# Modulated, normalised block with four projected mixer branches and output projection

A Trainium2 kernel in Tile, and a series of changes to it. Each change is traced through the code, then its result is given.

The kernel normalises rows of x, scales and shifts them by modulation sums, and projects them with matmuls whose operands are split into a high and a low part, `uh`/`ul` and `wh`/`wl`. `startup` loads the x tiles, forms the scale sums of four groups from `wmr` tiles, builds the sixteen `U[0, k]` pairs and computes two raw gate tiles, which `keep_gate` stores in `gpk[0]`. Two halves then run units of four branches, woven together by Python generators, and an output projection follows. Tile orders data accesses and hands out slots per tag; `inorder`, `behind` and `issue_after` add order between chosen instructions. The pools and tags that the changes press on are `io` with 20 buffers, `uh` and `ul` with 16 each, `ip` with 3 and `z` with 2.

## The inputs

The reference program's inputs, by name, type and shape:

~~~text
x_prompt: float32 [1, 1024, 2048]
x_sample: float32 [1, 32, 2048]
cache_k: float32 [1, 1, 2048, 8, 64]
cache_v: float32 [1, 1, 2048, 8, 64]
state_conv_a: float32 [1, 1, 3, 1024]
state_ssm: float32 [1, 1, 8, 64, 128]
state_conv_c: float32 [1, 1, 3, 512]
state_mlstm_c: float32 [1, 1, 4, 128, 128]
state_mlstm_n: float32 [1, 1, 4, 128]
state_mlstm_m: float32 [1, 1, 4]
state_conv_d: float32 [1, 1, 30, 512]
c_prompt: float32 [1, 2048]
c_sample: float32 [1, 2048]
w_mod: float32 [1, 2048, 6144]
b_mod: float32 [1, 6144]
w_in: float32 [1, 2048, 6160]
conv_a_w: float32 [1, 4, 1024]
conv_a_b: float32 [1, 1024]
dt_bias: float32 [1, 8]
a_log: float32 [1, 8]
d_skip: float32 [1, 8]
norm_a_w: float32 [1, 512]
conv_c_w: float32 [1, 4, 512]
conv_c_b: float32 [1, 512]
wq_c: float32 [1, 4, 128, 128]
wk_c: float32 [1, 4, 128, 128]
wv_c: float32 [1, 4, 128, 128]
ig_bias: float32 [1, 4]
fg_bias: float32 [1, 4]
norm_c_w: float32 [1, 512]
skip_c: float32 [1, 512]
conv_d_w: float32 [1, 31, 512]
conv_d_b: float32 [1, 512]
ln_d_g: float32 [1, 512]
ln_d_b: float32 [1, 512]
w_out: float32 [1, 2048, 2048]
ln_g: float32 [1, 2048]
ln_b: float32 [1, 2048]
~~~

## The kernel

This version passes the check below. Parts that the changes do not touch are left out, as marked.

~~~python
import concourse.bass as bass
import concourse.tile as tile
from concourse import mybir
from concourse._compat import with_exitstack
from concourse.masks import make_identity
F32 = mybir.dt.float32
F32R = mybir.dt.float32r
AF = mybir.ActivationFunctionType
ALU = mybir.AluOpType
PSUM = bass.MemoryType.PSUM
DRAM = bass.MemoryType.DRAM
P = 128
D = 2048
KD = D // P
SMP = 32
PAST = 2048
EPS = 1e-5
ALPHA = 2.0 ** 0.25
QSCALE = 0.125
KSCALE = 128.0 ** -0.5
CLAMP = 80.0
_CST = {}
# ... lines 23 to 31 left out
NCST = _n
T_ZA, T_XA, T_BA, T_CA = 0, 4, 8, 10
T_Q, T_K, T_V, T_G = 12, 16, 20, 24
T_XC, T_ZC = 28, 32
T_AD, T_BD, T_GD = 36, 40, 44
ORDER = (
# ... lines 38 to 47 left out
SLOT = 608
@with_exitstack
def step_kernel(ctx, tc, xp, xs, cst, wmss, wmg, bgate, win, wsm, wout, lng, lnb, ck, cv,
# ... lines 51 to 54 left out
    cp = ctx.enter_context(tc.tile_pool(name="cp", bufs=1))
    up = ctx.enter_context(tc.tile_pool(name="up", bufs=KD))
    wp = ctx.enter_context(tc.tile_pool(name="wp", bufs=3))
    io = ctx.enter_context(tc.tile_pool(name="io", bufs=20))
    wk = ctx.enter_context(tc.tile_pool(name="wk", bufs=13))
    sp = ctx.enter_context(tc.tile_pool(name="sp", bufs=2))
    dp = ctx.enter_context(tc.tile_pool(name="dp", bufs=1, space=DRAM))
    ps_ip = ctx.enter_context(tc.tile_pool(name="ps_ip", bufs=3, space=PSUM))
    ps_z = ctx.enter_context(tc.tile_pool(name="ps_z", bufs=2, space=PSUM))
    ps_s = ctx.enter_context(tc.tile_pool(name="ps_s", bufs=2, space=PSUM))
    ps_a = ctx.enter_context(tc.tile_pool(name="ps_a", bufs=1, space=PSUM))
    uid = [0]
    def nm(s):
        uid[0] += 1
        return f"{s}_{uid[0]}"
    def IO(s="io"):
        return io.tile([P, SLOT], F32, tag="io", name=nm(s))
    def WK(s="wk", shape=None):
        return wk.tile(shape or [P, SLOT], F32, tag="wk", name=nm(s))
    def ZT(s="z"):
        return ps_z.tile([P, 512], F32, tag="z", name=nm(s))
    def ST(s="s"):
        return ps_s.tile([P, 512], F32, tag="s", name=nm(s))
    def AT(s="a"):
        return ps_a.tile([P, 512], F32, tag="a", name=nm(s))
    def SM(w, s="sm", bufs=2, tag=None):
        return sp.tile([P, w], F32, tag=tag or f"sm_{s}", name=nm(s), bufs=bufs)
    def g4(ap, n):
        return ap.rearrange("p (a b) -> p a b", a=n)
    V = nc.vector
    A = nc.scalar
    G = nc.gpsimd
    T = nc.tensor
    cs = cp.tile([P, NCST], F32, name="cs")
    nc.sync.dma_start(cs, cst)
    def C(name, i=0, n=1):
        o, w = _CST[name]
        return cs[:, o + i:o + i + n]
    ident = cp.tile([P, P], F32, name="ident")
    make_identity(nc, ident)
    ones = cp.tile([P, P], F32, name="ones")
    G.memset(ones, 1.0)
    tri = cp.tile([P, P], F32, name="tri")
    G.affine_select(out=tri, in_=ones, pattern=[[1, P]], compare_op=ALU.is_ge, fill=0.0,
                    base=0, channel_multiplier=-1)
    eps = cp.tile([P, 1], F32, name="eps")
    G.memset(eps, EPS)
    mhalf = cp.tile([P, 1], F32, name="mhalf")
    G.memset(mhalf, -0.5)
    sel1 = cp.tile([P, 64], F32, name="sel1")
    sel2 = cp.tile([P, 64], F32, name="sel2")
    tmpsel = cp.tile([P, 64], F32, name="tmpsel")
# ... lines 107 to 112 left out
    sgn = cp.tile([P, 1], F32, name="sgn")
    G.memset(sgn, 1.0)
    G.memset(sgn[32:64, :], -1.0)
    sbias = cp.tile([P, 1], F32, name="sbias")
    G.tensor_tensor(sbias, C("rb"), sgn, op=ALU.mult)
    mulc = cp.tile([P, 1], F32, name="mulc")
# ... lines 119 to 121 left out
    cpad = cp.tile([P, 2 * KD + 30], F32, name="cpad")
    V.memset(cpad[:, 2 * KD:], 0.0)
    V.tensor_copy(cpad[:, 0:2 * KD], C("cT", 0, 32))
    sel2c = cp.tile([P, 2], F32, name="sel2c")
    G.tensor_tensor(sel2c, ident[:, 0:2], ident[:, 32:34], op=ALU.add)
    G.tensor_tensor(sel2c, sel2c, ident[:, 64:66], op=ALU.add)
    G.tensor_tensor(sel2c, sel2c, ident[:, 96:98], op=ALU.add)
    mhi = cp.tile([6, 1], F32, name="mhi")
    mlo = cp.tile([6, 1], F32, name="mlo")
# ... lines 131 to 133 left out
    sel64 = cp.tile([P, 64], F32, name="sel64")
    G.tensor_tensor(sel64, ident[:, 0:64], ident[:, 64:128], op=ALU.add)
    shiftH = cp.tile([P, KD, 2], F32R, name="shiftH")
    shiftL = cp.tile([P, KD, 2], F32R, name="shiftL")
    biasT = cp.tile([P, 49, 2], F32, name="biasT")
    scale1 = cp.tile([P, KD, 2], F32, name="scale1")
    ca_car = cp.tile([P, 8, 3], F32, name="ca_car")
    cc_car = cp.tile([P, 4, 3], F32, name="cc_car")
    cd_car = cp.tile([P, 4, 30], F32, name="cd_car")
    cas_o = cp.tile([P, 8, 3], F32, name="cas_o")
    ccs_o = cp.tile([P, 4, 3], F32, name="ccs_o")
    cds_o = cp.tile([P, 4, 30], F32, name="cds_o")
    hstate = [cp.tile([P, 256], F32, name=f"hst{g}") for g in range(2)]
    cnst = [cp.tile([P, 130], F32, name=f"cn{h}") for h in range(4)]
    mcar = cp.tile([64, 1], F32, name="mcar")
    ksc = dp.tile([4, P, 512], F32, name="ksc")
    vsc = dp.tile([4, P, 512], F32, name="vsc")
    ysc = [dp.tile([KD, P, 544], F32, name=f"ysc{h}") for h in range(2)]
    gsc = dp.tile([2, D], F32, name="gsc")
    usc = dp.tile([KD, P, 512], F32, name="usc")
    gpk = [dp.tile([4, P, 544], F32, name=f"gpk{h}") for h in range(2)]
    def behind(ins, other):
        if other is not None:
            tc.add_manual_dep(ins.ins, other.ins.name, mybir.DependencyInfo(
                mybir.DependencyClass.NoSync, mybir.DependencyReason.DATA), reason="order")
        return ins
    inorder = tc.keep_in_program_order
    begun = [None]
    def mod_sum(o, kq, ws):
        for i in (3, 0, 1, 2):
            c0 = 2 * (4 * kq + i)
            yield T.matmul(o[32 * i:32 * i + 32], cpad[:, c0:c0 + 32], ws[i][:, 0:512], start=(kq == 0),
                           stop=(kq == 3), skip_group_check=True)
    def mod_group(g, part):
        o = ZT("mod")
        for kq in range(4):
            ws = []
            for i in range(4):
                wr = IO("wmr")
                nc.sync.dma_start(wr[:, 0:512], wmss[g, 4 * kq + i, part])
                ws.append(wr)
                if i < 3:
                    yield 1
            with tc.high_priority():
                after = None
                for mm in mod_sum(o, kq, ws):
                    after = behind(mm, after)
            yield 1
        mod_columns(g, part, o, lambda i: i)
    def mod_columns(g, part, o, pin):
        pc = ST("modc")
        mr = WK("mr")
        V.tensor_copy(mr[:, 0:512], o)
        for j in range(4):
            pin(T.matmul(pc[:, 2 * j:2 * j + 2], mr[:, j * P:(j + 1) * P], sel2c, start=True, stop=True))
        ks = slice(4 * g, 4 * g + 4)
        if part == 1:
            V.scalar_tensor_tensor(scale1[:, ks, :], g4(pc[:, 0:8], 4), 1.0,
                                   C("bmod", 16 + 4 * g, 4).to_broadcast([P, 4, 2]), op0=ALU.add, op1=ALU.add)
        else:
            sh = SM(8, "shf")
            V.tensor_tensor(g4(sh, 4), g4(pc[:, 0:8], 4), C("bmod", 4 * g, 4).to_broadcast([P, 4, 2]), op=ALU.add)
            V.tensor_copy(shiftH[:, ks, :], g4(sh, 4))
            V.tensor_tensor(shiftL[:, ks, :], g4(sh, 4), shiftH[:, ks, :].bitcast(F32), op=ALU.subtract)
            for k in range(4 * g, 4 * g + 4):
                shift_columns(0, k)
    def load_norm(src, rows, keep):
        tiles = []
        for q in range(4):
            if keep and q < 3:
                t = up.tile([P, 546], F32, tag=("uh", "ul")[(len(keep) + q) % 2], name=nm("x"))
            else:
                t = (IO if keep else WK)("x")
            d = nc.sync.dma_start(t[:rows, 0:512], src[:, q * 512:(q + 1) * 512])
            if keep:
                inorder(d)
            tiles.append(t)
        st = SM(24, "bst", 3)
        for q in range(4):
            V.bn_stats(st[:rows, q * 6:(q + 1) * 6], tiles[q][:rows, 0:512])
        mv = SM(2, "bmv", 10)
        V.bn_aggr(mv[:rows], st[:rows])
        rs = SM(1, "brs", 10)
        A.activation(rs[:rows], mv[:rows, 1:2], AF.Sqrt, bias=eps[:rows])
        V.reciprocal(rs[:rows], rs[:rows])
        if keep:
            nb = SM(1, "bnb", 3)
            V.scalar_tensor_tensor(nb[:rows], mv[:rows, 0:1], -1.0, rs[:rows], op0=ALU.mult, op1=ALU.mult)
            for q in range(4):
                A.activation(tiles[q][:rows, 0:512], tiles[q][:rows, 0:512], AF.Identity, bias=nb[:rows],
                             scale=rs[:rows])
        return tiles, mv, rs
    U = {}
    def new_u(h, k):
        U[h, k] = (up.tile([P, 546], F32R, tag="uh", name=nm("uh")), up.tile([P, 546], F32R, tag="ul", name=nm("ul")))
        return U[h, k]
    def shift_columns(h, k):
        uh, ul = U[h, k]
        G.tensor_copy(uh[:, 0:2], shiftH[:, k, :].bitcast(F32))
        G.tensor_copy(ul[:, 0:2], shiftL[:, k, :].bitcast(F32))
    def build_u0(xts, k):
        uh, ul = new_u(0, k)
        uf = WK("uf")
        q, o = divmod(k, 4)
        pt = ST("xt")
        for t in range(4):
            inorder(T.transpose(pt[:, t * P:(t + 1) * P], xts[t][0][q][:, o * P:(o + 1) * P], ident))
        pt2 = AT("xt2")
        inorder(T.transpose(pt2[:, 0:SMP], xts[4][0][q][0:SMP, o * P:(o + 1) * P], ident[0:SMP, 0:SMP]))
        for pp, n, c0, j in ((pt, 512, 0, 0), (pt2, SMP, 512, 1)):
            A.activation(uf[:, c0:c0 + n], pp[:, 0:n], AF.Copy, scale=scale1[:, k, j:j + 1])
        V.tensor_copy(uh[:, 2:546], uf[:, 0:544])
        return (G.tensor_tensor(ul[:, 514:546], uf[:, 512:544], uh[:, 514:546].bitcast(F32), op=ALU.subtract),
                V.tensor_tensor(ul[:, 2:514], uf[:, 0:512], uh[:, 2:514].bitcast(F32), op=ALU.subtract))
    def prepare_u1(sts, k):
        xk = WK("xk")
        x4 = g4(xk[:, 0:512], 4)
        nc.sync.dma_start(x4, xp[512:, k * P:(k + 1) * P].rearrange("(t r) c -> r t c", r=P))
        for t in range(4):
            V.tensor_scalar(x4[:, t, :], x4[:, t, :], sts[t][1][:, 0:1], sts[t][2], op0=ALU.subtract, op1=ALU.mult)
        yield 1
        pt = ST("xt")
        for t in range(4):
            T.transpose(pt[:, t * P:(t + 1) * P], x4[:, t, :], ident)
        uf = WK("uf")
        A.activation(uf[:, 0:512], pt, AF.Copy, scale=scale1[:, k, 0:1])
        nc.sync.dma_start(usc[k], uf[:, 0:512])
    def build_u1(k):
        with tc.high_priority():
            uf = WK("uf")
            nc.sync.dma_start(uf[:, 0:512], usc[k])
            uh, ul = new_u(1, k)
            A.copy(uh[:, 2:514], uf[:, 0:512])
            V.tensor_tensor(ul[:, 2:514], uf[:, 0:512], uh[:, 2:514].bitcast(F32), op=ALU.subtract)
            shift_columns(1, k)
    def split_w(src, shape, pool=None):
        wr = wp.tile(shape, F32, tag="wr", name=nm("wr"), bufs=2)
        nc.sync.dma_start(wr, src)
        p, th, tl = (pool, "io", "io") if pool else (wp, "wh", "wl")
        wh = p.tile(shape, F32R, tag=th, name=nm("wh"))
        wl = p.tile(shape, F32R, tag=tl, name=nm("wl"))
        A.copy(wh, wr)
        V.tensor_tensor(wl, wr, wh.bitcast(F32), op=ALU.subtract)
        return wh, wl, wr
    def spans(h, shift):
        if h == 0:
            return ((0, 0, 2, 274), (274, 272, 0, 272)) if shift else ((2, 0, 0, 272), (274, 272, 0, 272))
        return ((0, 0, 2, 258), (258, 256, 0, 256)) if shift else ((2, 0, 0, 512),)
    def col_tile(h, tid, shift=None):
        if shift is None:
            shift = h == 0
        src = win[tid]
        with tc.high_priority():
            w = [split_w(src[:, q * 1024:(q + 1) * 1024].rearrange("p (a b) -> p a b", a=8), [P, 8, P])
                 for q in range(2)]
        res = []
        sp_ = spans(h, shift)
        for i, (c0, t0, o, n) in enumerate(sp_):
            pt = ps_ip.tile([P, 512], F32, tag="ip", name=nm("ip"))
            for k in range(KD):
                uh, ul = U[h, k]
                wh, wl, _ = w[k // 8]
                T.matmul(pt[:, 0:n], wh[:, k % 8, :], uh[:, c0:c0 + n], start=(k == 0), stop=False)
                T.matmul(pt[:, 0:n], wh[:, k % 8, :], ul[:, c0:c0 + n], start=False, stop=False)
                T.matmul(pt[:, 0:n], wl[:, k % 8, :], uh[:, c0:c0 + n], start=False, stop=(k == KD - 1))
                if (i, k) == ((0, KD - 1) if len(sp_) > 1 else (0, 7)):
                    yield 1
            if o:
                with tc.high_priority():
                    V.tensor_copy(biasT[:, tid, :], pt[:, 0:o])
            res.append((pt[:, o:n], t0, n - o))
        return res
    def evac(res, fn, tid, gap=0, base=0):
        with tc.high_priority():
            for pt, t0, n in res:
                m = min(n, 512 - t0)
                fn(base + t0, pt[:, 0:m], biasT[:, tid, 0:1])
                if n > m:
                    fn(base + 512 + gap, pt[:, m:n], biasT[:, tid, 1:2])
    def act_to(dst, func):
        def fn(o, p, b):
            A.activation(dst[:, o:o + p.shape[1]], p, func, bias=b)
        return fn
    def dve_to(dst):
        def fn(o, p, b):
            V.tensor_scalar(dst[:, o:o + p.shape[1]], p, b, None, op0=ALU.add)
        return fn
    R = {}
    def narrow(h):
        w = 544 if h == 0 else 512
        wb, hi = [], []
        with tc.high_priority():
            for q in range(2):
                wr = wp.tile([P, 8, P], F32, tag="wr", name=nm("wr"), bufs=2)
                nc.sync.dma_start(wr, wsm[:, q * 1024:(q + 1) * 1024].rearrange("p (a b) -> p a b", a=8))
                b_ = wp.tile([P, 8, P], F32R, tag="wh", name=nm("wb"))
                h_ = wp.tile([P, 8, P], F32R, tag="wl", name=nm("whi"))
                A.copy(b_, wr)
                V.tensor_copy(h_, wr)
                for c in (16, 48, 80):
                    V.tensor_tensor(b_[:, :, c:c + 8], wr[:, :, c:c + 8], h_[:, :, c:c + 8].bitcast(F32),
                                    op=ALU.subtract)
                    V.tensor_scalar(h_[:, :, c:c + 8], wr[:, :, c:c + 8], 0.0, None, op0=ALU.mult)
                wb.append(b_)
                hi.append(h_)
        raw = WK("raw")
        res = []
        for c0, t0, o, n in spans(h, h == 0):
            pt = ps_ip.tile([P, 512], F32, tag="ip", name=nm("ipn"))
# ... lines 343 to 388 left out
        bm = sp.tile([64, 5, 130], F32, tag="bm", name=nm("bm"), bufs=1)
# ... lines 390 to 405 left out
        acd = dp.tile([8, 544], F32, name=f"acd{h}")
        bmd = dp.tile([4, nch, 130], F32, name=f"bmd{h}")
# ... lines 408 to 410 left out
        col = sp.tile([P, 5, 32], F32, tag="col", name=nm("col"), bufs=2)
# ... lines 412 to 423 left out
    mprev0 = cp.tile([64, 1], F32, name="mprev0")
    def conv_in(h, tap, car, st, j):
        t = IO("cin")
        if h == 0:
            V.memset(t[:, 0:tap - 1], 0.0)
            V.tensor_copy(t[:, tap - 1 + 512:2 * (tap - 1) + 512], st)
        else:
            V.tensor_copy(t[:, 0:tap - 1], car[:, j, :])
        return t
    def conv_run(h, t, tap, wname, j, bname):
        acc = IO("cv")
        n = 512 if h == 1 else 512 + tap - 1 + SMP
        V.tensor_scalar(acc[:, 0:n], t[:, 0:n], C(wname, j * tap), C(bname, j), op0=ALU.mult, op1=ALU.add)
        for i in range(1, tap):
            V.scalar_tensor_tensor(acc[:, 0:n], t[:, i:i + n], C(wname, j * tap + i), acc[:, 0:n],
                                   op0=ALU.mult, op1=ALU.add)
        return acc
    def conv_keep(h, t, tap, car, so, j):
        p = tap - 1
        G.tensor_copy(car[:, j, :], t[:, 512:512 + p])
        if h == 0:
            G.tensor_copy(so[:, j, :], t[:, 512 + p + SMP:512 + 2 * p + SMP])
    YA = {}
    def a_unit(h, g):
# ... lines 448 to 471 left out
        H = hstate[g]
        nch = 5 if h == 0 else 4
        def weights(c, n, cc):
# ... lines 475 to 491 left out
            bt = sp.tile([P, P], F32, tag="bt", name=nm("bt"))
# ... lines 493 to 495 left out
            gt = sp.tile([P, P], F32, tag="gt", name=nm("gt"))
            V.tensor_tensor(gt[0:n, 0:n], pg[0:n, 0:n], tri[0:n, 0:n], op=ALU.mult)
            L = WK("L", [P, 4, P])
# ... lines 499 to 510 left out
        def outputs(c, n, cc, L, xd, bt, el, ce):
            first = h == 0 and c == 0
            Hc = H
            if c == 4:
                Hc = sp.tile([P, 256], F32, tag="hs", name=nm("hs"), bufs=1)
# ... lines 516 to 558 left out
        YA[h, g] = yg
    def rsq(dst, src, scale):
        A.activation(dst, src, AF.Sqrt, bias=eps, scale=scale)
        V.reciprocal(dst, dst)
    def add4(tiles, n):
        s = WK("sum")
        G.tensor_tensor(s[:, 0:n], tiles[0][:, 0:n], tiles[1][:, 0:n], op=ALU.add)
        G.tensor_tensor(s[:, 0:n], s[:, 0:n], tiles[2][:, 0:n], op=ALU.add)
        G.tensor_tensor(s[:, 0:n], s[:, 0:n], tiles[3][:, 0:n], op=ALU.add)
        return s
    def sum_channels(s, n):
        out = []
        for c0 in range(0, n, 512):
            m = min(512, n - c0)
            pt = ST("sum")
            T.matmul(pt[:, 0:m], ones, s[:, c0:c0 + m], start=True, stop=True)
            out.append((pt, c0, m))
        return out
    def put_y(h, row, t, gap):
        nc.sync.dma_start(ysc[h][row, :, 0:512], t[:, 0:512])
        if h == 0:
            nc.sync.dma_start(ysc[h][row, :, 512:544], t[:, 512 + gap:544 + gap])
    def a_finish(h):
# ... lines 582 to 584 left out
        for t in ys:
            s = WK("sq")
            A.activation(s[:, 0:n], t[:, 0:n], AF.Square)
            sq.append(s)
        su = add4(sq, n)
        yield 1
        rs = WK("rs")
        for pt, c0, m in sum_channels(su, n):
            rsq(rs[:, c0:c0 + m], pt[:, 0:m], 1.0 / 512)
        yield 1
        for j, t in enumerate(ys):
            V.scalar_tensor_tensor(t[:, 0:n], t[:, 0:n], C("naw", j), rs[:, 0:n], op0=ALU.mult, op1=ALU.mult)
            put_y(h, j, t, 3)
    def stick(z, rows, nk, diag, carry):
        s = WK("s")
        kp = WK("kp")
        A.activation(s[0:rows, 0:nk], z, AF.Sigmoid, scale=QSCALE)
        A.activation(kp[0:rows, 0:nk], z, AF.Sigmoid, scale=-QSCALE)
        if diag is not None:
            diag(s, kp)
        pr = WK("pr")
        init = 1.0
        if carry is not None:
            A.copy(pr[0:rows, nk:nk + 1], carry[0:rows, 0:1])
            init = carry[0:rows, 0:1]
        V.tensor_tensor_scan(pr[0:rows, 0:nk][:, ::-1], kp[0:rows, 0:nk][:, ::-1], kp[0:rows, 0:nk][:, ::-1],
                             initial=init, op0=ALU.mult, op1=ALU.bypass)
        m = nk - 1 if carry is None else nk
        V.tensor_tensor(s[0:rows, 0:m], s[0:rows, 0:m], pr[0:rows, 1:m + 1], op=ALU.mult)
        return s, pr
    SQ = {}
    def parts(t, name, n=512):
        th = io.tile([P, 512], F32R, tag="io", name=nm(name + "h"))
        tl = io.tile([P, 512], F32R, tag="io", name=nm(name + "l"))
        A.copy(th, t[:, 0:n])
        V.tensor_tensor(tl, t[:, 0:n], th.bitcast(F32), op=ALU.subtract)
        return th, tl
    def products(out, x, y, start, stop):
        T.matmul(out, x[0], y[0], start=start, stop=False)
        T.matmul(out, x[0], y[1], start=False, stop=False)
        T.matmul(out, x[1], y[0], start=False, stop=stop)
    def b_gate(p):
        res = yield from col_tile(0, T_G + p, False)
        keep_gate(p, res)
        yield 2
    def keep_gate(p, res):
        t = WK("graw")
        with tc.high_priority():
            for pt, t0, n in res:
                A.copy(t[:, t0:t0 + n], pt)
        nc.sync.dma_start(gpk[0][p], t[:, 0:544])
    def b_unit(h, p):
        n = 544 if h == 0 else 512
        tt = {}
        for name, tid in (("q", T_Q + p), ("k", T_K + p), ("v", T_V + p)):
            res = yield from col_tile(h, tid)
            t = IO(name)
            evac(res, act_to(t, AF.Identity) if name == "q" else dve_to(t), tid)
            tt[name] = t
            yield 2 if (h, name) == (0, "v") else 1
        if h == 1:
            res = yield from col_tile(h, T_G + p, True)
            gs = WK("g")
            evac(res, act_to(gs, AF.Silu), T_G + p)
# ... lines 649 to 654 left out
        for t in range(4):
            T.transpose(pv[:, t * P:(t + 1) * P], v[:, t * P:(t + 1) * P], ident)
        vt = IO("vt")
        V.tensor_copy(vt[:, 0:512], pv)
        nc.sync.dma_start(
            o_vp[h * 512:(h + 1) * 512, p * P:(p + 1) * P].rearrange("(t r) c -> r t c", r=P),
            g4(vt[:, 0:512], 4))
        if h == 0:
# ... lines 663 to 665 left out
            pv2 = ST("pv2")
            T.transpose(pv2[0:SMP, 0:P], v[:, 512:544], ident)
            vs = sp.tile([SMP, P], F32, tag="vs", name=nm("vs"), bufs=4)
            V.tensor_copy(vs, pv2[0:SMP, 0:P])
            nc.sync.dma_start(o_vs[:, p * P:(p + 1) * P], vs)
            gq = p // 2
            if p % 2 == 0:
                SQ[gq] = []
            qb = sp.tile([P, SMP], F32, tag="qb", name=nm("qb"), bufs=2)
            G.tensor_copy(qb, q[:, 512:544])
            ks = sp.tile([P, SMP], F32, tag="ks", name=nm("ks"), bufs=4)
            G.tensor_copy(ks, k[:, 512:544])
            SQ[gq].append((qb, ks, vs))
        if h == 1:
            prev_ = []
            for src in (ksc, vsc):
                t = (WK if src is ksc else IO)("prev")
                nc.sync.dma_start(t[:, 0:512], src[p])
                prev_.append(parts(t, "prev") if src is ksc else t)
        yield 1
        def front(i, st, kk, m, dg):
            def diag(s, kp):
                b = slice(i * P, (i + 1) * P)
                G.affine_select(out=s[:, b], in_=s[:, b], pattern=[[-1, P]], compare_op=ALU.is_gt,
                                fill=0.0, base=0, channel_multiplier=1)
                G.affine_select(out=kp[:, b], in_=kp[:, b], pattern=[[-1, P]], compare_op=ALU.is_gt,
                                fill=1.0, base=0, channel_multiplier=1)
            w = []
            for j in range(2):
                d = slice(64 * j, 64 * j + 64)
                z = ZT("z")
                products(z[:, 0:max(m, 256)], [t[d, i * P:(i + 1) * P] for t in qs],
                         [t[d, 0:max(m, 256)] for t in kk], True, True)
                wj, st[j] = stick(z[:, 0:m], P, m, diag if dg else None, st[j])
                w.append(wj)
            return w
        def turned(w, m):
            wts = []
            for b0 in range(0, m // P, 2):
                nb = min(2, m // P - b0)
                c = slice(0, 2 * nb * P)
                pw = ST("wt")
# ... lines 708 to 747 left out
    def b_sample(gq):
# ... lines 749 to 751 left out
        def diag(s, kp):
            for b in range(4):
                r = slice(32 * b, 32 * b + 32)
                G.affine_select(out=s[r, 0:SMP], in_=s[r, 0:SMP], pattern=[[-1, SMP]], compare_op=ALU.is_gt,
                                fill=0.0, base=0, channel_multiplier=1)
                G.affine_select(out=kp[r, 0:SMP], in_=kp[r, 0:SMP], pattern=[[-1, SMP]], compare_op=ALU.is_gt,
                                fill=1.0, base=0, channel_multiplier=1)
# ... lines 759 to 800 left out
        ys = sp.tile([P, 64], F32, tag="ysb", name=nm("ysb"), bufs=1)
# ... lines 802 to 804 left out
        yt = sp.tile([64, P], F32, tag="ysc", name=nm("ysc"), bufs=1)
# ... lines 806 to 809 left out
    def c_unit(h, hd):
# ... lines 811 to 844 left out
        if h == 0:
            v1s = sp.tile([SMP, 130], F32, tag="v1s", name=nm("v1s"), bufs=1)
# ... lines 847 to 850 left out
            bms = sp.tile([P, 1, 130], F32, tag="bms", name=nm("bms"), bufs=1)
# ... lines 852 to 855 left out
        def back(hn, o, L):
            ph = ST("ph")
            T.transpose(ph[:, 0:L], hn[0:L], ident[0:L, 0:L])
            A.copy(hT[:, o:o + L], ph[:, 0:L])
        todo = None
        for cf, nn, v1t, bmt in lists:
            L = P if cf < 4 else SMP
# ... lines 863 to 867 left out
            W = WK("W", [P, 4, P])
# ... lines 869 to 894 left out
            if cf == 4:
                CN = sp.tile([P, 130], F32, tag="cns", name=nm("cns"), bufs=1)
                nc.sync.dma_start(CN[:, 0:128], mcT[:, hd * P:(hd + 1) * P])
                V.tensor_copy(CN[:, 128:129], C("mn", hd))
            else:
                CN = cnst[hd]
            yield 1
            for c in range(nn):
# ... lines 903 to 929 left out
                hn = sp.tile([P, P], F32, tag="hn", name=nm("hn"))
# ... lines 931 to 950 left out
    YD = {}
# ... lines 952 to 958 left out
        def mul(o, p, b):
            c = slice(o, o + p.shape[1])
            V.scalar_tensor_tensor(t[:, c], p, b, sb[:, c], op0=ALU.add, op1=ALU.mult)
# ... lines 962 to 973 left out
    def d_gate(h, j):
        res = yield from col_tile(h, T_GD + j)
        gd = IO("gd")
        evac(res, act_to(gd, AF.Silu), T_GD + j, gap=30)
        if h == 0:
            V.memset(gd[:, 512:542], 0.0)
        YD[h, j].append(gd)
        yield 2
# ... lines 982 to 1028 left out
    Y, YS, OST, VAL = {}, {}, {}, {}
    def load_y(h, k):
# ... lines 1031 to 1040 left out
        yh = up.tile([P, 546], F32R, tag="uh", name=nm("yh"))
        yl = up.tile([P, 546], F32R, tag="ul", name=nm("yl"))
        A.copy(yh[:, 0:n], yf[:, 0:n])
        V.tensor_tensor(yl[:, 0:n], yf[:, 0:n], yh[:, 0:n].bitcast(F32), op=ALU.subtract)
        if h == 0:
            if k == 0:
                YS[0] = io.tile([P, KD, SMP], F32, tag="io", name=nm("ys2"))
            G.tensor_copy(YS[0][:, k, :], yf[:, 512:544])
        Y[h, k] = (yh, yl)
    def row_norm(st, m):
        mv = sp.tile([P, 2], F32, tag="omv", name=nm("omv"), bufs=5)
        V.bn_aggr(mv[0:m], st[0:m])
        rs = sp.tile([P, 2], F32, tag="ors", name=nm("ors"), bufs=5)
        A.activation(rs[0:m, 0:1], mv[0:m, 1:2], AF.Sqrt, bias=eps[0:m])
        V.reciprocal(rs[0:m, 0:1], rs[0:m, 0:1])
        V.scalar_tensor_tensor(rs[0:m, 1:2], mv[0:m, 0:1], -1.0, rs[0:m, 0:1], op0=ALU.mult, op1=ALU.mult)
        return rs
    def out_proj(h):
        for t in range(5 if h == 0 else 4):
            OST[h, t] = sp.tile([P, 24], F32, tag="ost", name=nm("ost"), bufs=9)
        blocks = [(b * 512, 512) for b in range(4)] if h == 0 else [
            (0, 512), (512, 512), (1024, 512), (1536, 256), (1792, 256)]
        for c0, w in blocks:
# ... lines 1064 to 1071 left out
            acc = [ps_ip.tile([P, 512], F32, tag="ip", name=nm("op")) for _ in range(3)] + [ZT("op")]
            if h == 0:
                accs = AT("ops")
            def weights(k0, n, pool=None):
                src = wout[b, k0 // 4, :, :].rearrange("p (a b) -> p a b", a=4)[:, k0 % 4:k0 % 4 + n, o:o + w]
                with tc.high_priority():
                    wh, wl, wr = split_w(src, [P, n, w], pool)
                    if h == 0:
                        sample(k0, wr)
                return [(k0 + i, wh[:, i, :], wl[:, i, :]) for i in range(n)]
            def sample(k0, wr):
                after = None
                for i in range(4):
                    k, x = k0 + i // 2, i % 2
                    mm = T.matmul(accs[32 * i:32 * i + 32, 0:256], YS[0][:, k, :], wr[:, i // 2, x * 256:(x + 1) * 256],
                                  start=(k0 == 0), stop=(k0 == KD - 2), skip_group_check=True)
                    after = behind(mm, after)
            def product(t, ws, first, last):
                c = slice(t * P, (t + 1) * P)
                for i, (k, wh, wl) in enumerate(ws):
                    yh, yl = Y[h, k]
                    T.matmul(acc[t][:, 0:w], yh[:, c], wh, start=(first and i == 0), stop=False)
                    T.matmul(acc[t][:, 0:w], yh[:, c], wl, start=False, stop=False)
                    T.matmul(acc[t][:, 0:w], yl[:, c], wh, start=False, stop=(last and i == len(ws) - 1))
# ... lines 1096 to 1158 left out
    GL = []
    def prepare1():
        for b in range(4):
# ... lines 1162 to 1167 left out
            hi = wk.tile([P, SLOT], F32R, tag="wk", name=nm("ghi"))
            A.copy(hi[0:6, 0:512], x[0:6, 0:512])
            V.tensor_tensor(x[0:6, 0:512], x[0:6, 0:512], hi[0:6, 0:512].bitcast(F32), op=ALU.subtract)
            V.tensor_scalar(x[0:6, 0:512], x[0:6, 0:512], mlo[0:6], None, op0=ALU.mult)
            V.scalar_tensor_tensor(hi[0:6, 0:512], hi[0:6, 0:512].bitcast(F32), mhi[0:6], x[0:6, 0:512],
                                   op0=ALU.mult, op1=ALU.add)
            GL.append(hi)
    def finish1(t):
        rs = row_norm(OST[1, t], P)
        m2 = sp.tile([P, 6], F32, tag="m2", name=nm("m2"), bufs=2)
        mh = sp.tile([P, 1], F32R, tag="mh", name=nm("mh"), bufs=2)
        G.memset(m2, 1.0)
        A.copy(mh, rs[:, 1:2])
        m23 = g4(m2, 2)
        V.tensor_copy(m23[:, :, 0], mh.bitcast(F32).to_broadcast([P, 2]))
        V.tensor_tensor(m23[:, :, 1], rs[:, 1:2].to_broadcast([P, 2]), mh.bitcast(F32).to_broadcast([P, 2]),
                        op=ALU.subtract)
        pt = ST("pm2")
        T.transpose(pt[0:6, 0:P], m2, ident)
        m2t = sp.tile([6, P], F32R, tag="m2t", name=nm("m2t"), bufs=2)
        A.copy(m2t, pt[0:6, 0:P])
        for b in range(4):
            pf = AT("pf") if b % 2 else ST("pf")
            T.matmul(pf, m2t, GL[b][0:6, 0:512], start=True, stop=True)
            val = VAL[1, t, b][:, 0:512]
            V.scalar_tensor_tensor(val, val, rs[:, 0:1], pf, op0=ALU.mult, op1=ALU.add)
            nc.sync.dma_start(o_yp[512 + t * P:512 + (t + 1) * P, b * 512:(b + 1) * 512], val)
    rsc = dp.tile([5 * P, D], F32, name="rsc")
    def startup():
        xts = [load_norm(xp[t * P:(t + 1) * P, :], P, "ab"[:1 + t % 2]) for t in range(4)]
        xts.append(load_norm(xs, SMP, "a"))
        w = [[], []]
        sp_ = spans(0, False)
        acc = [[ps_ip.tile([P, 512], F32, tag="ip", name=nm("ip")) for _ in range(2)],
               [ps_ip.tile([P, 512], F32, tag="ip", name=nm("ip")), ZT("ip")]]
        def load_weights(x, q):
            src = win[T_G + x][:, q * 1024:(q + 1) * 1024].rearrange("p (a b) -> p a b", a=8)
            wr = wp.tile([P, 8, P], F32, tag="wr", name=nm("wr"), bufs=2)
            inorder(nc.sync.dma_start(wr, src))
            if (x, q) != (1, 1):
                wh = wp.tile([P, 8, P], F32R, tag="wh", name=nm("wh"))
                wl = wp.tile([P, 8, P], F32R, tag="wl", name=nm("wl"))
                A.copy(wh, wr)
                V.tensor_tensor(wl, wr, wh.bitcast(F32), op=ALU.subtract)
                w[x].extend((wh[:, i, :], wl[:, i, :]) for i in range(8))
                return
            for c in range(2):
                wh = io.tile([P, 4, P], F32R, tag="io", name=nm("wh"))
                wl = io.tile([P, 4, P], F32R, tag="io", name=nm("wl"))
                A.copy(wh, wr[:, 4 * c:4 * c + 4, :])
                V.tensor_tensor(wl, wr[:, 4 * c:4 * c + 4, :], wh.bitcast(F32), op=ALU.subtract)
                w[x].extend((wh[:, i, :], wl[:, i, :]) for i in range(4))
        def quads(g):
            ws = []
            for kk in range(KD):
                wr = IO("wmr")
                begun[0] = inorder(nc.sync.dma_start(wr[:, 0:512], wmss[g, kk, 1]))
                ws.append(wr)
            if g < 2:
                load_weights(0, g)
                load_weights(1, g)
            o = ZT("mod")
            for kq in range(4):
                for mm in mod_sum(o, kq, ws[4 * kq:4 * kq + 4]):
                    inorder(mm)
                yield o
        def part(x, i, g):
            c0, t0, _, n = sp_[i]
            for k in range(4 * g, 4 * g + 4):
                uh, ul = U[0, k]
                wh, wl = w[x][k]
                o = acc[x][i][:, 0:n]
                inorder(T.matmul(o, wh, uh[:, c0:c0 + n], start=(k == 0), stop=False))
                inorder(T.matmul(o, wh, ul[:, c0:c0 + n], start=False, stop=False))
                inorder(T.matmul(o, wl, uh[:, c0:c0 + n], start=False, stop=(k == KD - 1)))
        def parts_of(g):
            for x in range(2):
                for i in range(2):
                    part(x, i, g)
                    yield 1
        m = quads(0)
        for _ in range(3):
            next(m)
        for g in range(4):
            o = next(m)
            m = quads(g + 1) if g < 3 else iter(())
            p = parts_of(g - 1) if g else iter(())
            next(p, None)
            mod_columns(g, 1, o, inorder)
            for i in range(4):
                if i < 3:
                    next(p, None)
                begun[1:] = build_u0(xts, 4 * g + i)
                if i < 3:
                    next(m, None)
        for _ in parts_of(3):
            pass
        for x in range(2):
            keep_gate(x, [(acc[x][i][:, 0:n], t0, n) for i, (_, t0, _, n) in enumerate(sp_)])
    startup()
    for i in begun:
        ctx.enter_context(tc.issue_after(i.ins))
    sts1 = []
    def small_states():
        nc.sync.dma_start(o_cas.rearrange("(j p) t -> p j t", p=P), cas_o)
        nc.sync.dma_start(o_ccs.rearrange("(j p) t -> p j t", p=P), ccs_o)
        nc.sync.dma_start(o_cds.rearrange("(j p) t -> p j t", p=P), cds_o)
    ticks = []
    def tick():
        while ticks:
            try:
                next(ticks[0])
                return
            except StopIteration:
                ticks.pop(0)
    def prep():
        todo = None
        for k in range(KD):
            g = prepare_u1(sts1, k)
            next(g)
            if todo:
                next(todo, None)
            todo = g
            yield 1
        next(todo, None)
    def stage1(g):
        for v in g:
            yield
            if v == 2:
                return
    def chain(*gs):
        for g in gs:
            yield from g
    def stage_n(g, n):
        for _ in range(n):
            yield next(g)
    def weave(mains, others, rate=2):
        total = sum(n for _, n in mains)
        done = 0
        at = [0] * len(others)
        for g, _ in mains:
            for _ in g:
                done += 1
                if done % rate == 0:
                    tick()
                for x, (o, n) in enumerate(others):
                    while at[x] * total < done * n:
                        at[x] += 1
                        next(o, None)
        for o, _ in others:
            for _ in o:
                pass
    prev = []
    for h in range(2):
        B = [b_unit(h, p) for p in range(4)]
# ... lines 1323 to 1334 left out
        if h == 0:
            follow["s"] = [b_sample(g) for g in range(2)], 5
        for n, (mains, others) in enumerate(ORDER):
            weave([(stage1(units[m[0]][0][int(m[1])]), units[m[0]][1]) for m in mains.split()],
                  [(follow[m[0]][0][int(m[1:] or 0)], follow[m[0]][1]) for m in others.split() if m[0] in follow]
# ... lines 1340 to 1361 left out
_OUTS = [
# ... lines 1363 to 1366 left out
def _layout(i):
# ... lines 1368 to 1370 left out
    taps = lambda a: a.T.reshape(-1, P, a.shape[0]).transpose(1, 0, 2).reshape(P, -1)
    def rows(parts):
        r = np.zeros((P, 1), np.float32)
        for r0, a in parts:
            r[r0:r0 + a.size, 0] = a.reshape(-1)
        return r
# ... lines 1377 to 1412 left out
def _unlayout(r):
    import numpy as np
    def group(y, k, v, ca, ssm, cc, mc, mn, mm, cd, L):
        return (
            k.T.reshape(1, 1, L, 8, 64), v.reshape(1, 1, L, 8, 64), ca.T.reshape(1, 1, 3, 1024),
            ssm.T.reshape(1, 1, 8, 64, 128), cc.T.reshape(1, 1, 3, 512),
            mc.reshape(P, 4, P).transpose(1, 2, 0).reshape(1, 1, 4, P, P), mn.T.reshape(1, 1, 4, P),
            mm.reshape(1, 1, 4), cd.T.reshape(1, 1, 30, 512),
        )
    out = (r[0].reshape(1, 1024, 2048), r[1].reshape(1, 32, 2048)) + group(None, *r[2:11], 1024) + group(
        None, *r[11:20], 32)
    return tuple(np.ascontiguousarray(a) for a in out)
def kernel(**inputs):
# ... lines 1426 to 1429 left out
    for name, a in _layout(inputs):
        arrays[f"in_{name}_dram"] = a
        args.append(nc.dram_tensor(f"in_{name}_dram", a.shape, mybir.dt.from_np(a.dtype), kind="ExternalInput").ap())
    for n, shape in enumerate(_OUTS):
        args.append(nc.dram_tensor(f"out_{n}_dram", shape, F32, kind="ExternalOutput").ap())
# ... lines 1435 to 1439 left out
~~~

## The check

Each version is built for the chip and then run in the instruction-level simulator with its race detector on. The run must end, and the outputs must be finite and agree with the reference within bounds. A version can fail by a data race (a PSUM bank conflict among them), a semaphore race, a deadlock, NaN or inf, wrong values, a read of memory that it has not written, or a refusal by the build. The simulator fills memory that was never written with NaN and refuses most reads of bytes that still belong to an earlier tile. Tile gives a tile its slot at its first write; tiles of one tag take their slots in the order in which the code first writes them, while other ready work may be reordered; a deadlock over slots is found when the kernel is built.

## Change 1, to the kernel above

~~~diff
--- before.py
+++ after.py
@@ -204,9 +204,7 @@
                 t = up.tile([P, 546], F32, tag=("uh", "ul")[(len(keep) + q) % 2], name=nm("x"))
             else:
                 t = (IO if keep else WK)("x")
-            d = nc.sync.dma_start(t[:rows, 0:512], src[:, q * 512:(q + 1) * 512])
-            if keep:
-                inorder(d)
+            nc.sync.dma_start(t[:rows, 0:512], src[:, q * 512:(q + 1) * 512])
             tiles.append(t)
         st = SM(24, "bst", 3)
         for q in range(4):
~~~

The change drops the `inorder` calls on the x-tile loads in `load_norm`, so those loads no longer keep program order with the other ordered DMAs. Two things are to be checked: whether the x tiles and the `wmr` tiles still get their `io` slots without a circular wait, and whether every `bn_stats` and normalising activation still waits for the load of its own tile.

`io` has 20 buffers. The code first writes five x tiles there, the `q == 3` tile of each kept `load_norm`, and then the sixteen `wmr` tiles of `quads(0)`. That order within the tag holds without `inorder`. Five x tiles and fifteen `wmr` tiles fill the pool, so the sixteenth `wmr` waits. The `mod_sum` matmuls at `kq == 0` read `cpad` and `ws[0]` to `ws[3]`, which are loaded, and write a free `z` slot. They read no x tile, so they run and free four `io` slots. The other x tiles take 7 of 16 `uh` slots and 8 of 16 `ul` slots, so no x load waits for a slot.

Each load writes `t[:rows, 0:512]`, and `V.bn_stats` reads the same tile. Tile derives that wait from the accesses; the removed call ordered a load only against other instructions. The in-place `A.activation` reads the tile, `nb` and `rs`. Both scalars come from `V.bn_aggr` over all four `st` parts, so it follows every load of its row block. Both places hold.

Verdict: it passes the check.

Result: the version passed the check.

## Change 2, to the kernel above

~~~diff
--- before.py
+++ after.py
@@ -158,7 +158,7 @@
                 mybir.DependencyClass.NoSync, mybir.DependencyReason.DATA), reason="order")
         return ins
     inorder = tc.keep_in_program_order
-    begun = [None]
+    begun = [None, None]
     def mod_sum(o, kq, ws):
         for i in (3, 0, 1, 2):
             c0 = 2 * (4 * kq + i)
@@ -220,8 +220,11 @@
             nb = SM(1, "bnb", 3)
             V.scalar_tensor_tensor(nb[:rows], mv[:rows, 0:1], -1.0, rs[:rows], op0=ALU.mult, op1=ALU.mult)
             for q in range(4):
-                A.activation(tiles[q][:rows, 0:512], tiles[q][:rows, 0:512], AF.Identity, bias=nb[:rows],
-                             scale=rs[:rows])
+                x = tiles[q][:rows, 0:512]
+                if q % 2:
+                    V.tensor_scalar(x, x, rs[:rows], nb[:rows], op0=ALU.mult, op1=ALU.add)
+                else:
+                    A.activation(x, x, AF.Identity, bias=nb[:rows], scale=rs[:rows])
         return tiles, mv, rs
     U = {}
     def new_u(h, k):
@@ -231,20 +234,28 @@
         uh, ul = U[h, k]
         G.tensor_copy(uh[:, 0:2], shiftH[:, k, :].bitcast(F32))
         G.tensor_copy(ul[:, 0:2], shiftL[:, k, :].bitcast(F32))
-    def build_u0(xts, k):
-        uh, ul = new_u(0, k)
-        uf = WK("uf")
+    def turn_x(xts, k):
         q, o = divmod(k, 4)
+        xT = up.tile([P, 546], F32, tag=("uh", "ul")[k % 2], name=nm("xT"))
         pt = ST("xt")
         for t in range(4):
             inorder(T.transpose(pt[:, t * P:(t + 1) * P], xts[t][0][q][:, o * P:(o + 1) * P], ident))
         pt2 = AT("xt2")
         inorder(T.transpose(pt2[:, 0:SMP], xts[4][0][q][0:SMP, o * P:(o + 1) * P], ident[0:SMP, 0:SMP]))
-        for pp, n, c0, j in ((pt, 512, 0, 0), (pt2, SMP, 512, 1)):
-            A.activation(uf[:, c0:c0 + n], pp[:, 0:n], AF.Copy, scale=scale1[:, k, j:j + 1])
-        V.tensor_copy(uh[:, 2:546], uf[:, 0:544])
-        return (G.tensor_tensor(ul[:, 514:546], uf[:, 512:544], uh[:, 514:546].bitcast(F32), op=ALU.subtract),
-                V.tensor_tensor(ul[:, 2:514], uf[:, 0:512], uh[:, 2:514].bitcast(F32), op=ALU.subtract))
+        if k % 2:
+            A.copy(xT[:, 0:512], pt)
+        else:
+            V.tensor_copy(xT[:, 0:512], pt)
+        V.tensor_copy(xT[:, 512:544], pt2[:, 0:SMP])
+        return xT
+    def build_u0(xT, k):
+        uh, ul = new_u(0, k)
+        for n, c0, j in ((512, 0, 0), (SMP, 512, 1)):
+            x, h = xT[:, c0:c0 + n], uh[:, 2 + c0:2 + c0 + n]
+            A.activation(h, x, AF.Copy, scale=scale1[:, k, j:j + 1])
+            ins = V.scalar_tensor_tensor(ul[:, 2 + c0:2 + c0 + n], x, scale1[:, k, j:j + 1], h.bitcast(F32),
+                                         op0=ALU.mult, op1=ALU.subtract)
+        return ins
     def prepare_u1(sts, k):
         xk = WK("xk")
         x4 = g4(xk[:, 0:512], 4)
@@ -1246,22 +1257,25 @@
                     part(x, i, g)
                     yield 1
         m = quads(0)
-        for _ in range(3):
-            next(m)
+        xT = []
+        for i in range(4):
+            o = next(m)
+            xT.extend(turn_x(xts, k) for k in range(4 * i, 4 * i + 4))
+        mod_columns(0, 1, o, inorder)
         for g in range(4):
-            o = next(m)
+            for k in range(4 * g, 4 * g + 4):
+                begun[1] = build_u0(xT[k], k)
             m = quads(g + 1) if g < 3 else iter(())
-            p = parts_of(g - 1) if g else iter(())
-            next(p, None)
-            mod_columns(g, 1, o, inorder)
-            for i in range(4):
-                if i < 3:
-                    next(p, None)
-                begun[1:] = build_u0(xts, 4 * g + i)
-                if i < 3:
-                    next(m, None)
-        for _ in parts_of(3):
-            pass
+            p = parts_of(g)
+            for i in range(3):
+                o = next(m, None)
+                if i < 2:
+                    next(p)
+            o = next(m, None)
+            next(p)
+            if g < 3:
+                mod_columns(g + 1, 1, o, inorder)
+            next(p)
         for x in range(2):
             keep_gate(x, [(acc[x][i][:, 0:n], t0, n) for i, (_, t0, _, n) in enumerate(sp_)])
     startup()
~~~

The change transposes all sixteen x blocks into `xT` tiles under the tags `uh` and `ul`, scales them later in `build_u0`, and splits the normalisation between two engines. Two things are to be checked: whether `mod_columns` writes each group of `scale1` before `build_u0` reads it, and whether `uh` and `ul` have a free slot at each first write, through the last `k`.

`mod_columns(0, 1, o, inorder)` stands before the first `build_u0` and writes `scale1` for k 0 to 3. Each trip with `g < 3` calls `mod_columns(g + 1, 1, o, inorder)` before the next trip's builds. Every scale is written before it is read.

`up` has 16 slots per tag. The x tiles take 7 `uh` and 8 `ul`; `turn_x` adds eight `xT` tiles to each, even k in `uh` and odd k in `ul`. All transposes precede the builds, so the x slots come free, and each `xT[k]` is freed by its own build. The `U[0, k]` tiles stay, because every `col_tile` of the first half reads all sixteen.

At k = 15, `uh` holds 15 tiles and has one free slot, since `xT[14]` is gone. `ul` holds k 0 to 14, which is 15, plus `xT[15]`: all 16. The first write of the last `ul` is `V.scalar_tensor_tensor`, which itself reads `xT[15]`. It waits for a slot; `xT[15]` waits for it to run; the 15 others wait for `col_tile` reads, whose three `ip` slots are held by `startup` sums that end with `U[0, 15]`. The circle is closed.

Verdict: it deadlocks.

Result: the version deadlocked.

~~~text
DeadlockException: Deadlock detected!
Tile v1s_1044_6587 (needed by I-6588, InstMemset from kernel.py::858) is waiting for a slot of tag 'v1s' of pool 'sp' (bufs=1); all of that tag's slots are held by v1s_888_5625.
Tile m2_3390_19930 (needed by I-19932, InstMemset from kernel.py::1190) is waiting for a slot of tag 'm2' of pool 'sp' (bufs=2); all of that tag's slots are held by m2_3367_19752, m2_3378_19838.
Tile wr_263_1226 (needed by I-1227, InstDMACopy from kernel.py::282) is waiting for a slot of tag 'wr' of pool 'wp' (bufs=2); all of that tag's slots are held by wr_217_995, wr_220_1001.
Tile ip_223_1007 (needed by I-1008, InstMatmult from kernel.py::307) is waiting for a slot of tag 'ip' of pool 'ps_ip' (bufs=3); all of that tag's slots are held by ip_41_279, ip_42_280, ip_43_281.
[cut]
~~~

## Change 3, to the kernel above

~~~diff
--- before.py
+++ after.py
@@ -243,8 +243,7 @@
         for pp, n, c0, j in ((pt, 512, 0, 0), (pt2, SMP, 512, 1)):
             A.activation(uf[:, c0:c0 + n], pp[:, 0:n], AF.Copy, scale=scale1[:, k, j:j + 1])
         V.tensor_copy(uh[:, 2:546], uf[:, 0:544])
-        return (G.tensor_tensor(ul[:, 514:546], uf[:, 512:544], uh[:, 514:546].bitcast(F32), op=ALU.subtract),
-                V.tensor_tensor(ul[:, 2:514], uf[:, 0:512], uh[:, 2:514].bitcast(F32), op=ALU.subtract))
+        V.tensor_tensor(ul[:, 2:546], uf[:, 0:544], uh[:, 2:546].bitcast(F32), op=ALU.subtract)
     def prepare_u1(sts, k):
         xk = WK("xk")
         x4 = g4(xk[:, 0:512], 4)
@@ -1221,7 +1220,7 @@
             ws = []
             for kk in range(KD):
                 wr = IO("wmr")
-                begun[0] = inorder(nc.sync.dma_start(wr[:, 0:512], wmss[g, kk, 1]))
+                inorder(nc.sync.dma_start(wr[:, 0:512], wmss[g, kk, 1]))
                 ws.append(wr)
             if g < 2:
                 load_weights(0, g)
@@ -1231,42 +1230,33 @@
                 for mm in mod_sum(o, kq, ws[4 * kq:4 * kq + 4]):
                     inorder(mm)
                 yield o
-        def part(x, i, g):
-            c0, t0, _, n = sp_[i]
-            for k in range(4 * g, 4 * g + 4):
-                uh, ul = U[0, k]
-                wh, wl = w[x][k]
-                o = acc[x][i][:, 0:n]
-                inorder(T.matmul(o, wh, uh[:, c0:c0 + n], start=(k == 0), stop=False))
-                inorder(T.matmul(o, wh, ul[:, c0:c0 + n], start=False, stop=False))
-                inorder(T.matmul(o, wl, uh[:, c0:c0 + n], start=False, stop=(k == KD - 1)))
-        def parts_of(g):
-            for x in range(2):
-                for i in range(2):
-                    part(x, i, g)
-                    yield 1
-        m = quads(0)
-        for _ in range(3):
-            next(m)
+        def part(x, g):
+            for i, (c0, t0, _, n) in enumerate(sp_):
+                for k in range(4 * g, 4 * g + 4):
+                    uh, ul = U[0, k]
+                    wh, wl = w[x][k]
+                    o = acc[x][i][:, 0:n]
+                    inorder(T.matmul(o, wh, uh[:, c0:c0 + n], start=(k == 0), stop=False))
+                    inorder(T.matmul(o, wh, ul[:, c0:c0 + n], start=False, stop=False))
+                    inorder(T.matmul(o, wl, uh[:, c0:c0 + n], start=False, stop=(k == KD - 1)))
+        for o in quads(0):
+            pass
         for g in range(4):
-            o = next(m)
+            mod_columns(g, 1, o, inorder)
             m = quads(g + 1) if g < 3 else iter(())
-            p = parts_of(g - 1) if g else iter(())
-            next(p, None)
-            mod_columns(g, 1, o, inorder)
-            for i in range(4):
-                if i < 3:
-                    next(p, None)
-                begun[1:] = build_u0(xts, 4 * g + i)
-                if i < 3:
-                    next(m, None)
-        for _ in parts_of(3):
-            pass
+            build_u0(xts, 4 * g)
+            build_u0(xts, 4 * g + 1)
+            o = next(m, None)
+            build_u0(xts, 4 * g + 2)
+            build_u0(xts, 4 * g + 3)
+            next(m, None)
+            part(0, g)
+            next(m, None)
+            part(1, g)
+            next(m, None)
         for x in range(2):
             keep_gate(x, [(acc[x][i][:, 0:n], t0, n) for i, (_, t0, _, n) in enumerate(sp_)])
     startup()
-    for i in begun:
-        ctx.enter_context(tc.issue_after(i.ins))
     sts1 = []
     def small_states():
         nc.sync.dma_start(o_cas.rearrange("(j p) t -> p j t", p=P), cas_o)
~~~

The change reorders `startup` by whole groups, merges the `ul` subtraction into one instruction, and removes the `issue_after` contexts that used `begun`. Two things are to be checked: whether later instructions, free to be scheduled among those of `startup`, leave every slot wait satisfiable, and whether each `part` call finds its `U` tiles and `w` entries written and `acc[1][1]` a `z` slot.

Slots of one tag follow code order, so a later instruction that is ready early takes no slot ahead of a startup tile. Startup's own waits are therefore the ones to settle. In `io`, five x tiles leave 15 slots for sixteen `wmr` of `quads(0)`; the matmuls at `kq == 0` free four. `quads(1)` adds four `wh`/`wl` tiles, so 20 tiles want 15 slots; later groups want 16 of 11. Five are missing each time, and `kq` 0 and 1 free eight. Those matmuls, and the transposes between them, read none of the waiting tiles.

Each trip calls `next(m, None)` four times, so `o` is complete before the next `mod_columns`. The builds of k 4g to 4g+3 precede both `part` calls. `quads(0)` gives `w` entries 0 to 7; `quads(1)`, begun in trip 0, gives 8 to 15, first needed in trip 2.

The two `z` slots are first written by mod 0, mod 1, `acc[1][1]`, mod 2, mod 3. `mod_columns` reads out mod 0 before `acc[1][1]`, mod 1 before mod 2 and mod 2 before mod 3. The merged subtraction covers the same columns, 2 to 545.

Verdict: it passes the check.

Result: the version passed the check.

## Change 4, on top of change 1

~~~diff
--- before.py
+++ after.py
@@ -218,8 +218,11 @@
             nb = SM(1, "bnb", 3)
             V.scalar_tensor_tensor(nb[:rows], mv[:rows, 0:1], -1.0, rs[:rows], op0=ALU.mult, op1=ALU.mult)
             for q in range(4):
-                A.activation(tiles[q][:rows, 0:512], tiles[q][:rows, 0:512], AF.Identity, bias=nb[:rows],
-                             scale=rs[:rows])
+                x = tiles[q][:rows, 0:512]
+                if q % 2:
+                    V.tensor_scalar(x, x, rs[:rows], nb[:rows], op0=ALU.mult, op1=ALU.add)
+                else:
+                    A.activation(x, x, AF.Identity, bias=nb[:rows], scale=rs[:rows])
         return tiles, mv, rs
     U = {}
     def new_u(h, k):
@@ -229,20 +232,29 @@
         uh, ul = U[h, k]
         G.tensor_copy(uh[:, 0:2], shiftH[:, k, :].bitcast(F32))
         G.tensor_copy(ul[:, 0:2], shiftL[:, k, :].bitcast(F32))
-    def build_u0(xts, k):
-        uh, ul = new_u(0, k)
-        uf = WK("uf")
+    def turn_x(xts, k):
         q, o = divmod(k, 4)
+        xT = up.tile([P, 546], F32, tag=("uh", "ul")[k % 2], name=nm("xT")) if k < KD - 1 else IO("xT")
         pt = ST("xt")
         for t in range(4):
             inorder(T.transpose(pt[:, t * P:(t + 1) * P], xts[t][0][q][:, o * P:(o + 1) * P], ident))
         pt2 = AT("xt2")
         inorder(T.transpose(pt2[:, 0:SMP], xts[4][0][q][0:SMP, o * P:(o + 1) * P], ident[0:SMP, 0:SMP]))
-        for pp, n, c0, j in ((pt, 512, 0, 0), (pt2, SMP, 512, 1)):
-            A.activation(uf[:, c0:c0 + n], pp[:, 0:n], AF.Copy, scale=scale1[:, k, j:j + 1])
-        V.tensor_copy(uh[:, 2:546], uf[:, 0:544])
-        return (G.tensor_tensor(ul[:, 514:546], uf[:, 512:544], uh[:, 514:546].bitcast(F32), op=ALU.subtract),
-                V.tensor_tensor(ul[:, 2:514], uf[:, 0:512], uh[:, 2:514].bitcast(F32), op=ALU.subtract))
+        if k % 2:
+            A.copy(xT[:, 0:512], pt)
+        else:
+            V.tensor_copy(xT[:, 0:512], pt)
+        V.tensor_copy(xT[:, 512:544], pt2[:, 0:SMP])
+        return xT
+    def build_u0(xT, k):
+        uh, ul = new_u(0, k)
+        x, h = xT[:, 0:512], uh[:, 2:514]
+        A.activation(h, x, AF.Copy, scale=scale1[:, k, 0:1])
+        x2, h2 = xT[:, 512:544], uh[:, 514:546]
+        A.activation(x2, x2, AF.Copy, scale=scale1[:, k, 1:2])
+        G.tensor_copy(h2, x2)
+        return (V.scalar_tensor_tensor(ul[:, 2:514], x, scale1[:, k, 0:1], h.bitcast(F32), op0=ALU.mult, op1=ALU.subtract),
+                G.tensor_tensor(ul[:, 514:546], x2, h2.bitcast(F32), op=ALU.subtract))
     def prepare_u1(sts, k):
         xk = WK("xk")
         x4 = g4(xk[:, 0:512], 4)
@@ -1244,22 +1256,25 @@
                     part(x, i, g)
                     yield 1
         m = quads(0)
-        for _ in range(3):
-            next(m)
+        xT = []
+        for i in range(4):
+            o = next(m)
+            xT.extend(turn_x(xts, k) for k in range(4 * i, 4 * i + 4))
+        mod_columns(0, 1, o, inorder)
         for g in range(4):
-            o = next(m)
+            for k in range(4 * g, 4 * g + 4):
+                begun[1:] = build_u0(xT[k], k)
             m = quads(g + 1) if g < 3 else iter(())
-            p = parts_of(g - 1) if g else iter(())
-            next(p, None)
-            mod_columns(g, 1, o, inorder)
-            for i in range(4):
-                if i < 3:
-                    next(p, None)
-                begun[1:] = build_u0(xts, 4 * g + i)
-                if i < 3:
-                    next(m, None)
-        for _ in parts_of(3):
-            pass
+            p = parts_of(g)
+            for i in range(3):
+                o = next(m, None)
+                if i < 2:
+                    next(p)
+            o = next(m, None)
+            next(p)
+            if g < 3:
+                mod_columns(g + 1, 1, o, inorder)
+            next(p)
         for x in range(2):
             keep_gate(x, [(acc[x][i][:, 0:n], t0, n) for i, (_, t0, _, n) in enumerate(sp_)])
     startup()
~~~

The change transposes all x blocks into `xT` tiles, the last in `io` and the others in `uh` or `ul`, before `build_u0` scales and splits them. Two things are to be checked: whether `uh`, `ul` and `io` have a free slot at each first write, and whether columns 512 to 543 of `xT`, scaled in place, reach `uh` and `ul` scaled exactly once.

The x tiles hold 7 `uh`, 8 `ul` and 5 `io` slots. `turn_x` puts eight `xT` tiles in `uh`, seven in `ul` and the last in `io`, so both `up` tags stand at 15 of 16. All transposes precede the builds and free the x slots. At k = 14, `uh` holds 14 tiles and `xT[14]`; at k = 15 each tag holds 15. One slot is free each time.

In `io`, `xT[15]` comes after the sixteen `wmr` of `quads(0)`, whose matmuls all stand before its transposes. `quads(1)` then wants 16 `wmr` and four weight tiles beside `xT[15]`, 21 in all; later groups also reach 21. The matmuls at `kq == 0` need only the first four `wmr` and supply the missing slot.

`A.activation(x2, x2, AF.Copy, scale=scale1[:, k, 1:2])` runs once per k, since each k is built once. By the Trainium skill's "ScalarE: Activation LUTs" page it applies the scale to its input. `G.tensor_copy(h2, x2)` and `G.tensor_tensor(ul[:, 514:546], x2, ...)` read that result and multiply nothing, so both parts carry the scale once.

Verdict: it passes the check.

Result: the version passed the check.
